# A change to a kernel

A Trainium2 kernel in raw Bass. Each change is traced through the code before it is run; then its result is given, and at the end why.

## The inputs

From the reference program:

~~~python
D_MODEL = 1024
BATCH = 1
SEQ = 512
DEPTH = 2
HEAD_DIM = 64
A_HEADS = 6
A_PATTERNS = ((128, 1), (512, 4), (2048, 16))
B_HEADS = 6
C_Q_HEADS = 6
C_KV_HEADS = 2
C_GROUP = C_Q_HEADS // C_KV_HEADS
C_WINDOW = 128
N_BRANCHES = 3
A_WIDTH = A_HEADS * HEAD_DIM
B_WIDTH = B_HEADS * HEAD_DIM
C_Q_WIDTH = C_Q_HEADS * HEAD_DIM
C_KV_WIDTH = C_KV_HEADS * HEAD_DIM
IN_SIZES = (A_WIDTH, A_WIDTH, A_WIDTH, B_WIDTH, B_WIDTH, B_WIDTH, B_HEADS,
            C_Q_WIDTH, C_KV_WIDTH, C_KV_WIDTH, N_BRANCHES * D_MODEL)
IN_COLS = sum(IN_SIZES)
BLOCK = 128
ROPE_THETA = 10000.0
RMS_EPS = 1e-6
NEG_INF = -1e30
PEER_HEADS = 8
PEER_DK = 256
PEER_DK_HALF = PEER_DK // 2
N_KEYS = 128
N_EXPERTS = N_KEYS * N_KEYS
PEER_TOPK = 16
PEER_CHUNK = 128
kernel_name = "hybrid_dilated_fox_swasink_peer"
_drawn_inputs = setup_inputs
def setup_inputs(seed: int = 0) -> dict:
    key = jax.random.key(seed)
    ks = jax.random.split(key, 18)
    f32 = jnp.float32
    def nrm(k, shape, scale):
        return jax.random.normal(k, shape, f32) * scale
    return {
        "x": nrm(ks[0], (BATCH, SEQ, D_MODEL), 1.0),
        "positions": jnp.broadcast_to(jnp.arange(SEQ, dtype=jnp.int32), (BATCH, SEQ)),
        "norm1_g": 1.0 + nrm(ks[1], (DEPTH, D_MODEL), 0.05),
        "w_in": nrm(ks[2], (DEPTH, D_MODEL, IN_COLS), D_MODEL ** -0.5),
        "b_forget": 2.0 + nrm(ks[3], (DEPTH, B_HEADS), 0.5),
        "sinks": nrm(ks[4], (DEPTH, C_Q_HEADS), 0.5),
        "b_gate": nrm(ks[5], (DEPTH, N_BRANCHES, D_MODEL), 0.1),
        "w_br_a": nrm(ks[6], (DEPTH, A_WIDTH, D_MODEL), A_WIDTH ** -0.5),
        "w_br_b": nrm(ks[7], (DEPTH, B_WIDTH, D_MODEL), B_WIDTH ** -0.5),
        "w_br_c": nrm(ks[8], (DEPTH, C_Q_WIDTH, D_MODEL), C_Q_WIDTH ** -0.5),
        "w_out": nrm(ks[9], (DEPTH, D_MODEL, D_MODEL), D_MODEL ** -0.5),
        "norm2_g": 1.0 + nrm(ks[10], (DEPTH, D_MODEL), 0.05),
        "peer_wq": nrm(ks[11], (DEPTH, D_MODEL, PEER_HEADS * PEER_DK), D_MODEL ** -0.5),
        "peer_k1": nrm(ks[12], (DEPTH, N_KEYS, PEER_DK_HALF), PEER_DK_HALF ** -0.5),
        "peer_k2": nrm(ks[13], (DEPTH, N_KEYS, PEER_DK_HALF), PEER_DK_HALF ** -0.5),
        "peer_u": nrm(ks[14], (DEPTH, N_EXPERTS, D_MODEL), D_MODEL ** -0.5),
        "peer_v": nrm(ks[15], (DEPTH, N_EXPERTS, D_MODEL), PEER_HEADS ** -0.5),
        "final_g": 1.0 + nrm(ks[16], (D_MODEL,), 0.05),
    }
def setup_inputs(seed=0):
    import zlib
    import numpy as np
    out = dict(_drawn_inputs(seed))
    spreads = {}
    factors = {'sinks': 5.131}
    for name, (base, spread) in spreads.items():
        noise = np.random.default_rng([zlib.crc32(name.encode()), seed]).standard_normal(out[name].shape)
        drawn = base * np.exp(spread * noise) if base else spread * noise
        out[name] = __import__('jax').numpy.asarray(drawn.astype(out[name].dtype))
    for name, factor in factors.items():
        out[name] = (out[name] * factor).astype(out[name].dtype)
    return out
~~~

## The kernel

This version passes the check below. Parts that the changes do not touch are left out, as marked.

~~~python
from contextlib import ExitStack
import numpy as np
import concourse.bass as bass
from concourse import mybir
ALU = mybir.AluOpType
ACT = mybir.ActivationFunctionType
F32 = mybir.dt.float32
F32R = mybir.dt.float32r
I32 = mybir.dt.int32
U32 = mybir.dt.uint32
AX = mybir.AxisListType
P = 128
T, D = 512, 1024
NT, NK = T // P, D // P
DH = 64
HEADS = 6
HP = HEADS // 2
TOPK = 16
PH = 8
# ... lines 20 to 22 left out
CW = 2048
KV_CHUNKS, KV_COLS = 2, 4 * DH
KVW = NK // 2 * KV_COLS
PROJ_CHUNKS, PROJ_PARTS, PROJ_COLS = 4, 2, 454
F_COL, QA_COL, VA_COL = 0, 2 * HEADS, 2 * HEADS + 5 * P
OUT_PARTS = 2
EARLY, EARLY_CHUNKS = 4, 2
C_ATT, C_MRG, C_OUT, C_WQ, C_U, C_V = KV_CHUNKS + HP * PROJ_CHUNKS, NK * 3, 4, PH, 64, 64
P_MRG = C_ATT // 2
P_OUT = P_MRG + C_MRG // 2
P_WQ = P_OUT + C_OUT // 2
P_U = P_WQ + C_WQ // 2
P_V = P_U + C_U // 2
# ... lines 36 to 50 left out
FILLED = SLOTS - 1
PROJ_GROUPS = PROJ_CHUNKS * NT * NK // 2
# ... lines 53 to 60 left out
FIND_STEPS = 14
# ... lines 62 to 67 left out
E = 32
TU = TD - E
KQ = P // E
E_TILE, E_ROWS = NDT - 1, slice(P - E, P)
G_RING, G_PER_STEP, G_TOK = 4, 3, 4
GROUPS = TU // G_TOK
G_STEPS = -(-GROUPS // G_PER_STEP)
G_SHORT = G_STEPS * G_PER_STEP - GROUPS
J_G = FIND_STEPS // 2
J_TAIL = J_G + G_STEPS // 2
# ... lines 78 to 80 left out
V_LOADS, I_PER_LOAD = 16, 8
V_CHUNKS = C_V // V_LOADS
NR = 7
ROW_OPS = 2 * (E + P)
U_ROW_OPS = E + P
ROWS_IN_G, TAIL_STEPS = 96, C_U - FIND_STEPS - G_STEPS
# ... lines 87 to 95 stand in the diff
    return st * G_PER_STEP + b - G_SHORT
# ... lines 97 to 102 stand in the diff
ACT_PAIRS = (C_U - KEPT) // 2
TWO_PI = 2 * np.pi
ROUND = 1.5 * 2.0 ** 23
PI_PARTS = (6.28125, 0.00193500518798828125, TWO_PI - 6.28125 - 0.00193500518798828125)
PI_BELOW = float(np.nextafter(np.float32(np.pi), np.float32(0)))
def wait_alone(eng, sem, value, passed):
    eng.wait_ge(sem, value)
    eng.sem_inc(passed, 1)
class Count:
    def __init__(self, sem):
        self.sem, self.n = sem, 0
# ... lines 114 to 117 left out
class Chain:
    def __init__(self, eng, sem, before, per, passed=None):
        self.eng, self.sem, self.before, self.per, self.n = eng, sem, before, per, 0
# ... lines 121 to 128 left out
    def end(self):
        assert self.n == self.per, (self.n, self.per)
def bc(ap, axis, n):
    ap = ap.unsqueeze(axis)
    shape = list(ap.shape)
    shape[axis] = n
    return ap.broadcast_to(shape)
# ... lines 136 to 144 left out
def build(nc, a, out):
    DEPTH = a["bgate"].shape[1]
    act_d = nc.dram_tensor("act_d", (C_U, P, 2 * TU), F32, kind="Internal").ap()
    gate_d = nc.dram_tensor("gate_d", (SLICES, P, P * SLICE), F32, kind="Internal").ap()
    with ExitStack() as ctx:
        def sb(name, shape, dt=F32, to=ctx):
# ... lines 151 to 157 stand in the diff
        hi = [sb(f"hi{s}", [P, CW], F32R) for s in range(2)]
        lo = [sb(f"lo{s}", [P, CW], F32R) for s in range(2)]
        ident, iota = sb("ident_sb", [P, P]), sb("iota_sb", [P, P])
        spread = sb("spread_sb", [P, P])
        mask = {0: sb("mask_a", [P, T]), 1: sb("mask_b", [P, T]), 2: sb("mask_c", [P, 2 * P])}
        select = sb("select_sb", [P, 2, P], F32R)
        norm_g = sb("norm_g", [P, 2 * DEPTH, NK])
        final_g = raw[1][:, 0:D]
# ... lines 166 to 172 left out
        zero_r = sb("zero_r", [P, T], F32R)
# ... lines 174 to 177 left out
        oT_hi = sb("oT_hi", [P, HP * BRANCHES, T], F32R, mixer)
        oT_lo = sb("oT_lo", [P, HP * BRANCHES, T], F32R, mixer)
# ... lines 180 to 204 left out
        x_row = sb("x_row", [P, D])
        ids = sb("ids", [P, P], U32)
        act_row, g_row, w_row = sb("act_row", [P, P]), sb("g_row", [P, P]), sb("w_row", [P, P])
        ids_e = sb("ids_e", [P, E], U32)
        act_e, g_e, w_e = sb("act_e", [P, E]), sb("g_e", [P, E]), sb("w_e", [P, E])
# ... lines 210 to 226 left out
        x_e = y_e = rows[:, NR]
# ... lines 228 to 240 left out
        dve_passed, pool_passed, sp_passed, act_passed = (
            sem(n) for n in ("dve_passed", "pool_passed", "sp_passed", "act_passed"))
        raw_in = [sem(f"raw_in{s}") for s in range(2)]
        hi_done, lo_done, w_used = sem("hi_done"), sem("lo_done"), sem("w_used")
        hi0_done, lo0_done = sem("hi0_done"), sem("lo0_done")
# ... lines 246 to 258 left out
        gate_ps, br_ps, sig_done, gated, acc_link, mg_hi_done, mg_lo_done, out_ps = (
            sem(n) for n in ("gate_ps", "br_ps", "sig_done", "gated", "acc_link", "mg_hi_done", "mg_lo_done", "out_ps"))
        q_ev, sc_ps, sc_ev = sem("q_ev"), sem("sc_ps"), sem("sc_ev")
        topk_link, look_link, shift_ready, exp_ready, idx_done, g_done, idx_ps, idx_ev = (
            sem(n) for n in ("topk_link", "look_link", "shift_ready", "exp_ready", "idx_done", "g_done", "idx_ps", "idx_ev"))
# ... lines 264 to 269 stand in the diff
        oh_act_link, oh_act_done = sem("oh_act_link"), sem("oh_act_done")
        rows_in = [sem(f"rows_in{r}") for r in range(NR)]
        act_out = [sem(f"act_out{s}") for s in range(2)]
        oh_done, g_ps, g_ev = sem("oh_done"), sem("g_ps"), sem("g_ev")
        gate_out = [sem(f"gate_out{s}") for s in range(2)]
# ... lines 275 to 279 left out
        CR = 2
# ... lines 281 to 286 left out
        block = ctx.enter_context(nc.Block())
# ... lines 288 to 290 left out
        def _(sp):
            for tt in X_TILES[0]:
                sp.dma_start(h[:, tt], a["x"][:, tt]).then_inc(x_in[tt], 16)
            def load_raw(p, s):
                sp.wait_ge(lo_done, 2 * p + s + 1)
                sp.dma_start(raw[s][:], a["stream"][2 * p + s]).then_inc(raw_in[s], 16)
            for l in range(DEPTH):
# ... lines 298 to 303 left out
                def load_gates(v, slot, part):
                    first = V_LOADS - 1 if isinstance(v, int) and v == 0 else v - 1
# ... lines 306 to 321 left out
                for s in range(KV_CHUNKS):
                    sp.wait_ge(lo_done, 2 * lp + s + 1)
                    sp.dma_start(raw[s][:, 0:KVW], a["stream"][2 * lp + s, :, 0:KVW]).then_inc(raw_in[s], 16)
# ... lines 325 to 327 left out
                wait_alone(sp, g_ev, GROUPS * (l + 1) + G_RING, sp_passed)
# ... lines 329 to 332 left out
                wait_alone(sp, g_ps, GROUPS * (l + 1) + G_RING, sp_passed)
# ... lines 334 to 344 left out
            sp.wait_ge(lo_done, 2 * DEPTH * PAIRS + CR)
# ... lines 346 to 351 left out
        def _(pool):
# ... lines 353 to 357 left out
            for l in range(DEPTH):
# ... lines 359 to 364 left out
                def split_lo(p, s):
                    pool.wait_ge(hi_done, 2 * p + s + 1)
                    pool.tensor_tensor(lo[s][:], raw[s][:], hi[s][:].bitcast(F32), ALU.subtract).then_inc(lo_done, 1)
                wait_alone(pool, out_ps, OUT_PARTS * (NT - 1) * l + 1, pool_passed)
                pool.dma_start(x_row[:], a["norm_rows"][l]).then_inc(norm_in, 16)
                wait_alone(pool, lo_done, 2 * (lp + P_WQ) + 1 + CR, pool_passed)
# ... lines 371 to 374 left out
                for c in HALVED:
                    s = c % 2
                    for i in range(2):
                        half = slice(i * HALF, (i + 1) * HALF)
                        if i == 0:
                            pool.wait_ge(hi0_done, len(HALVED) * l + c - 1)
                        else:
                            pool.wait_ge(hi_done, 2 * (lp + P_U) + c + 1)
# ... lines 383 to 389 stand in the diff
                    which = ids_e[:, k:k + 1] if k < E else ids[:, k - E:k - E + 1]
# ... lines 391 to 396 stand in the diff
                act.wait_ge(raw_in[s], 16 * p + 16)
                act.wait_ge(w_used, 2 * p + s + 1)
                act.activation(hi[s][:, 0:n], raw[s][:, 0:n], ACT.Copy).then_inc(hi_done, 1)
            def ahead(p, s, n=CW):
                split_hi(p + s, 1 - s, n)
            def tile(tt):
                return slice(tt * P, tt * P + P)
            for dst, src in ident_loads:
                act.dma_start(dst[:], src).then_inc(ident_in, 16)
            act.sem_inc(q_ev, CR)
            act.sem_inc(sc_ev, CR)
# ... lines 408 to 410 left out
            act.sem_inc(g_ev, G_RING)
# ... lines 412 to 423 left out
            def x_split_hi(q):
                for k in range(NK):
                    act.wait_ge(x_ps, NK * q + k + 1)
                    act.activation(xT_hi[:, k], ps[k][:], ACT.Copy, scale=norm_g[:, q, k:k + 1]).then_inc(x_hi, 1)
            for l in range(DEPTH):
# ... lines 429 to 444 left out
                act.wait_ge(w_used, 2 * lp + KV_CHUNKS + CR)
# ... lines 446 to 450 left out
                def proj_evict(b, r, tt):
# ... lines 452 to 455 left out
                    else:
                        act.wait_ge(w_used, 2 * (lp + KV_CHUNKS // 2 + (b - l * HP) * (PROJ_CHUNKS // 2) + r) + 2 + CR)
                    act.activation(proj[:, tt, r * PROJ_COLS:(r + 1) * PROJ_COLS],
                                   ps[PROJ_BANK + tt][:, 0:PROJ_COLS], ACT.Copy).then_inc(proj_ev, 1)
# ... lines 460 to 472 left out
                act.activation(cum[:], fg[:, 1], ACT.Copy).then_inc(cum_hi, 1)
                def attention(hp, last):
                    b = l * HP + hp
                    for x in (1, 3, 5):
                        act.wait_ge(heads_ps, 6 * b + x + 1)
                        act.activation(kT[TRANSPOSED[x][1]][:], ps[HB[x]][:], ACT.Copy).then_inc(heads_act, 1)
                    for w in range(NW + 1):
# ... lines 480 to 492 left out
                        for hh in range(2 if w > 0 else 0):
# ... lines 494 to 498 left out
                            act.activation(pT[:, hh, 0:nk], ps[TURN_BANK][:, 0:nk], ACT.Copy).then_inc(pt_done, 1)
# ... lines 500 to 507 left out
                def tasks(hp, w, last):
                    if last and w in LAST_HI_AT:
# ... lines 510 to 515 left out
                        if i == 1:
                            done.then_inc(hi_done, 1)
# ... lines 518 to 520 left out
                def o_hi_split(b, hp, g):
                    act.wait_ge(pv_done, NW * b + NT * g + NT + 1)
                    act.activation(oT_hi[:, bass.ds(hp * 3 + STEPS[NT * g][0], 1), :].rearrange("p o t -> p (o t)"),
                                   ps[O_BANK][:], ACT.Copy).then_inc(o_hi, 1)
# ... lines 525 to 527 left out
                for M in range(C_MRG):
# ... lines 529 to 531 left out
                    if M < EARLY:
                        act.wait_ge(w_used, 2 * (lp + P_MRG) + M // 2 + 1 + CR)
# ... lines 534 to 538 left out
                    if br == 2:
                        act.wait_ge(acc_link, 2 * (l * NK + cb) + 2)
                        act.activation(mg_hi[:, cb], acc[:], ACT.Copy).then_inc(mg_hi_done, 1)
# ... lines 542 to 545 left out
                def q_evac(n, s):
                    act.wait_ge(w_used, 2 * (lp + P_WQ) + n + 1 + CR)
# ... lines 548 to 551 left out
                def s_evac(n, s):
                    act.wait_ge(sc_ps, l * PH + n + 1 + CR)
# ... lines 554 to 568 left out
                def gelu(j, s, which, kept=False):
                    k, dst = l * C_U + 2 * j + s, act_k if kept else act_s
                    if which == 0:
                        act.wait_ge(u0_ps, k + 1)
                        if kept:
                            wait_alone(act, g_ps, GROUPS * (l + 1) + G_RING, act_passed)
# ... lines 575 to 578 left out
                    else:
                        act.wait_ge(w_used, 2 * (lp + P_U + j) + s + 1 + CR)
                        act.activation(dst[:, s, 1, 0:TU], ps[1][:, 0:TU], ACT.Gelu).then_inc(gelu1, 1)
                def store_act(j, s):
                    wait_alone(act, gelu0, l * C_U + 2 * j + s + 2, act_passed)
                    act.wait_ge(gelu1, l * C_U + 2 * j + s + 2)
                    act.dma_start(act_d[2 * j + s], act_s[:, s].rearrange("p i t -> p (i t)")).then_inc(act_out[s], 16)
                def hi_half(c, i):
                    s, half = c % 2, slice(i * HALF, (i + 1) * HALF)
                    act.wait_ge(raw_in[s], 16 * (lp + P_U + c // 2) + 16)
                    if i == 0:
                        act.wait_ge(u0_ps, l * C_U + c - 1)
                    else:
                        act.wait_ge(w_used, 2 * (lp + P_U) + c + 1)
                    act.activation(hi[s][:, half], raw[s][:, half], ACT.Copy).then_inc(hi_done if i else hi0_done, 1)
                for st in range(FIND_STEPS):
                    if st + 1 not in HALVED:
                        ahead(lp + P_U + st // 2, st % 2)
                    if st == EXP_STEP:
                        act.wait_ge(shift_ready, l + 1)
                        act.dma_start(x_e[E_ROWS], a["norm_rows"][l, E_ROWS]).then_inc(norm_e_in, 16)
# ... lines 600 to 604 left out
                    for tt in IDX_AT.get(st, ()):
# ... lines 606 to 608 left out
                        act.activation(gT[:, tile(tt)], ps[2 + tt][:, 2 * P:3 * P], ACT.Copy).then_inc(idx_ev, 1)
                    store_act(st // 2, st % 2)
                def g_evac(q):
                    w, sl = q // PER_SLICE // 2, q // PER_SLICE % 2
                    act.wait_ge(g_ps, l * GROUPS + q + 1 + G_RING)
                    if q % PER_SLICE == 0 and not w == l == 0:
                        act.wait_ge(gate_out[sl], 16 * (l * ((SLICES + 1 - sl) // 2) + w))
                    src = ps[4 + q % G_RING][:].rearrange("p (t i) -> p i t", t=G_TOK)
                    dst = gate_s[:, sl, :, q % PER_SLICE * G_TOK:(q % PER_SLICE + 1) * G_TOK]
                    act.activation(dst, src, ACT.Copy).then_inc(g_ev, 1)
                def store_gates(w):
                    act.wait_ge(g_ev, l * GROUPS + (w + 1) * PER_SLICE + G_RING)
                    act.dma_start(gate_d[w], gate_s[:, w % 2].rearrange("p i t -> p (i t)")).then_inc(gate_out[w % 2], 16)
                def onehots(q, n):
                    slot = q % G_RING
# ... lines 624 to 630 left out
                                   bias=one[:, 0:1]).then_inc(oh_act_done, 1)
                wait_alone(act, idx_ev, NDT * (l + 1) + 1, act_passed)
                for st in range(G_STEPS):
                    j, s = J_G + st // 2, st % 2
                    ahead(lp + P_U + j, s)
# ... lines 636 to 643 stand in the diff
                        if b < 2:
                            gelu(j, s, b)
                        if q >= 0:
                            g_evac(q)
# ... lines 648 to 651 left out
                def weights_hi(k, s):
                    act.wait_ge(prod_done, l * C_V + k + 1)
                    act.wait_ge(w_used, 2 * (lp + P_V) + k + 1)
                    act.activation(w_hi[:, s], acts_of(k, s), ACT.Copy).then_inc(w_hi_done, 1)
                def tail_steps(j):
                    for s in range(2):
                        ahead(lp + P_U + j, s)
# ... lines 659 to 663 left out
                for c in range(KEPT):
                    j, s = ACT_PAIRS + c // 2, c % 2
                    ahead(lp + P_U + j, s)
# ... lines 667 to 677 left out
                act.wait_ge(row_done, ROW_OPS * l + U_ROW_OPS)
                act.activation(w_row[:], act_row[:], ACT.Gelu).then_inc(row_gelu, 1)
# ... lines 680 to 684 left out
                for x in range(0, NK, 2):
                    act.wait_ge(v_ps, NK * l + x + 1)
                    act.activation(yT[:, V_BLOCKS[x]], ps[V_BLOCKS[x]][:, 0:TU], ACT.Copy).then_inc(yT_act, 1)
                squares(2 * l + 2)
        @block.vector
        def _(dve):
            def split_lo(p, s, n=CW):
                dve.wait_ge(hi_done, 2 * p + s + 1)
                dve.tensor_tensor(lo[s][:, 0:n], raw[s][:, 0:n], hi[s][:, 0:n].bitcast(F32), ALU.subtract).then_inc(lo_done, 1)
            def ahead(p, s, n=CW):
                split_lo(p + s, 1 - s, n)
            dve.sem_inc(lo_done, CR)
            dve.sem_inc(o_lo, 1)
            dve.sem_inc(gated, CR)
            dve.sem_inc(w_done, CR)
# ... lines 700 to 719 left out
            def row_scale(q, i):
# ... lines 721 to 724 left out
                if q < 2 * DEPTH:
                    dve.tensor_scalar(xs[:, tt], h[:, tt], rstd[:, tt:tt + 1], None, ALU.mult).then_inc(xs_done, 1)
                else:
                    dve.wait_ge(final_in, 16)
                    dve.scalar_tensor_tensor(out=xs[:, tt], in0=h[:, tt], scalar=rstd[:, tt:tt + 1], in1=final_g,
                                             op0=ALU.mult, op1=ALU.mult).then_inc(out_ready, 1)
            def x_split_lo(q):
                for k in range(NK):
                    dve.wait_ge(x_hi, NK * q + k + 1)
                    dve.scalar_tensor_tensor(out=xT_lo[:, k], in0=ps[k][:], scalar=norm_g[:, q, k:k + 1],
                                             in1=xT_hi[:, k].bitcast(F32), op0=ALU.mult, op1=ALU.subtract).then_inc(x_lo, 1)
            def o_split_lo(b, hp, g):
                o = bass.ds(hp * 3 + STEPS[NT * g][0], 1)
                dve.wait_ge(o_hi, NG * b + g + 1)
                dve.tensor_tensor(oT_lo[:, o, :].rearrange("p o t -> p (o t)"), ps[O_BANK][:],
                                  oT_hi[:, o, :].rearrange("p o t -> p (o t)").bitcast(F32),
                                  ALU.subtract).then_inc(o_lo, 1)
            found, looked = Count(topk_link), Count(look_link)
            for l in range(DEPTH):
# ... lines 744 to 750 left out
                if l == 0:
                    dve.tensor_scalar(sink[:], sink[:], -1.0, None, ALU.mult).then_inc(sink_link, 1)
# ... lines 753 to 796 left out
                def attention(hp, last):
# ... lines 798 to 804 left out
                    def maxima(w):
# ... lines 806 to 810 left out
                        for hh in range(2):
# ... lines 812 to 814 left out
                            wait_alone(dve, s_ps, 2 * (NW * b + w) + hh + 1, dve_passed)
                            dve.tensor_tensor_reduce(lg[:, w % 2, hh, 0:nk], ps[hh][:, 0:nk], m, SCALE, -3e38,
                                                     ALU.add, ALU.max, mx[:, u:u + 1]).then_inc(mx_link, 1)
                        dve.wait_ge(mx_link, 2 * (NW * b + w) + 2)
                        if br == 2:
                            den_chain(dve.scalar_tensor_tensor(out=nmx[:, pair], in0=mx[:, pair], scalar=-1.0, in1=nsink,
                                                               op0=ALU.mult, op1=ALU.min))
                            dve.tensor_tensor(esink[:, pair], nmx[:, pair], nsink, ALU.subtract).then_inc(lg_done, 1)
                        else:
                            dve.tensor_scalar(nmx[:, pair], mx[:, pair], -1.0, None, ALU.mult).then_inc(lg_done, 1)
                    def scaled(w):
# ... lines 826 to 832 left out
                        for hh in range(2):
                            u = 2 * w + hh
                            dve.tensor_scalar(lg[:, w % 2, hh, 0:nk], lg[:, w % 2, hh, 0:nk], rden[:, u:u + 1], None,
                                              ALU.mult).then_inc(pn_done, 1)
                    for w in range(NW):
# ... lines 838 to 850 left out
                        if last and w in LAST_LO_AT:
                            c, i = LAST_LO_AT[w]
                            p, s, part = lp + P_MRG + (c + 1) // 2, (c + 1) % 2, slice(i * HALF, (i + 1) * HALF)
                            if i == 0:
                                dve.wait_ge(hi_done, 2 * p + s + 1)
                            done = dve.tensor_tensor(lo[s][:, part], raw[s][:, part], hi[s][:, part].bitcast(F32), ALU.subtract)
                            if i == 1:
                                done.then_inc(lo_done, 1)
# ... lines 859 to 867 left out
                dve.scalar_tensor_tensor(out=cum[:], in0=cum[:].bitcast(F32), scalar=bforget[:, DEPTH:DEPTH + 1], in1=fg[:, 1],
                                         op0=ALU.mult, op1=ALU.add).then_inc(cum_lo, 1)
# ... lines 870 to 872 left out
                for M in range(C_MRG):
# ... lines 874 to 879 left out
                    else:
                        dve.wait_ge(w_used, 2 * (lp + P_MRG) + c + 1 + CR)
                    dst = acc if br == 0 else part
                    dve.tensor_tensor(dst[:], gates[:, M % 2], ps[M % 2][:], ALU.mult).then_inc(gated, 1)
                    dve.wait_ge(gated, l * C_MRG + M + 1 + CR)
                    if br > 0:
                        dve.tensor_tensor(acc[:], acc[:], part[:], ALU.add).then_inc(acc_link, 1)
                        dve.wait_ge(acc_link, 2 * (l * NK + cb) + br)
                    if br == 2:
                        dve.wait_ge(mg_hi_done, l * NK + cb + 1)
                        dve.tensor_tensor(mg_lo[:, cb], acc[:], mg_hi[:, cb].bitcast(F32), ALU.subtract).then_inc(mg_lo_done, 1)
                        dve.wait_ge(mg_lo_done, l * NK + cb + 1)
                for n in range(C_OUT):
                    s = n % 2
                    ahead(lp + P_OUT + n // 2, s)
                    for tt in range(NT if s else 0):
# ... lines 896 to 898 left out
                        else:
                            dve.wait_ge(w_used, 2 * (lp + P_OUT) + n + 1 + CR)
# ... lines 901 to 910 left out
                dve.tensor_tensor(x_row[:], x_row[:], xs[:, ROWED], ALU.mult).then_inc(x_row_done, 1)
# ... lines 912 to 928 left out
                for hd in range(PH):
                    of_head = slice(hd * TOPK, (hd + 1) * TOPK)
                    dve.wait_ge(sc_ev, l * PH + hd + 1 + CR)
# ... lines 932 to 945 left out
                dve.tensor_tensor(g_, s_, bc(s_[:, :, 0], 2, TOPK), ALU.subtract).then_inc(shift_ready, 1)
# ... lines 947 to 960 left out
                def low_half():
                    if next_chunk == HALVED.stop:
                        wait_alone(dve, lo_done, 2 * (lp + P_U) + next_chunk + CR, dve_passed)
# ... lines 964 to 990 left out
                dve.tensor_tensor(g_, g_, bc(g_sum[:], 2, TOPK), ALU.mult).then_inc(g_done, 1)
                dve.wait_ge(idx_done, NT * (l + 1))
                looked(dve.tensor_scalar(idx_t[:, ROWED, 0], idx_t[:, ROWED, 0], P * l, None, ALU.add))
                dve.wait_ge(look_link, looked.n)
                dve.scalar_tensor_tensor(out=ids[:], in0=idx_t[:, ROWED, 0], scalar=P, in1=idx_t[:, ROWED, 1],
                                         op0=ALU.mult, op1=ALU.add).then_inc(ids_done, 1)
                dve.wait_ge(g_done, l + 1)
                dve.tensor_copy(g_row[:], g_t[:, ROWED])
                quarter = lambda kq: slice(kq * E, (kq + 1) * E)
                extra = Chain(dve, e_link, 5 * l, 5)
                for kq in range(KQ):
                    dve.tensor_copy(g_e[quarter(kq)], g_t[E_ROWS, E_TILE, quarter(kq)])
                    part_ids = dve.scalar_tensor_tensor(
                        out=w_e[quarter(kq)], in0=idx_t[E_ROWS, E_TILE, 0, quarter(kq)], scalar=P,
                        in1=idx_t[E_ROWS, E_TILE, 1, quarter(kq)], op0=ALU.mult, op1=ALU.add)
                extra(part_ids)
                dve.tensor_scalar(ids_e[:], w_e[:], P * P * l, None, ALU.add).then_inc(ids_done, 1)
                def extra_tokens():
                    dve.wait_ge(norm_e_in, 16 * (l + 1))
                    extra(dve.scalar_tensor_tensor(out=x_e[E_ROWS], in0=h[E_ROWS, E_TILE], scalar=rstd[E_ROWS, E_TILE:E_TILE + 1],
                                                   in1=x_e[E_ROWS], op0=ALU.mult, op1=ALU.mult))
                    for kq in range(KQ - 1):
                        extra(dve.tensor_copy(x_e[quarter(kq)], x_e[E_ROWS]))
                    extra.end()
                def row_op(n):
                    N, k = ROW_OPS * l + n, (n % U_ROW_OPS - E) % P
# ... lines 1017 to 1026 stand in the diff
                        if n == U_ROW_OPS:
                            dve.wait_ge(e_weighed, l + 1)
                            last = dve.tensor_scalar(y_e, row, w_e[:, k], None, ALU.mult)
                        else:
                            last = dve.scalar_tensor_tensor(out=y_e, in0=row, scalar=w_e[:, k], in1=y_e, op0=ALU.mult, op1=ALU.add)
                    else:
                        dve.wait_ge(row_done, ROW_OPS * l + n)
                        last = dve.scalar_tensor_tensor(out=h[:, ROWED], in0=row, scalar=w_row[:, k], in1=h[:, ROWED],
                                                        op0=ALU.mult, op1=ALU.add)
                    last.then_inc(row_done, 1)
                def weigh_rows():
                    dve.wait_ge(row_gelu, l + 1)
                    dve.tensor_tensor(w_row[:], w_row[:], g_row[:], ALU.mult).then_inc(row_weighed, 1)
                    dve.wait_ge(row_weighed, l + 1)
                wait_alone(dve, idx_ev, NDT * (l + 1) + 1, dve_passed)
                def weigh_step(c):
                    s, k, v = c % 2, l * C_V + c, l * V_LOADS + c // V_CHUNKS
                    if c < KEPT:
                        wait_alone(dve, gelu0, C_U * (l + 1) - KEPT + c + 2, dve_passed)
                        dve.wait_ge(gelu1, C_U * (l + 1) - KEPT + c + 2)
# ... lines 1047 to 1052 left out
                    dve.tensor_tensor(a_, a_, g_in, ALU.mult).then_inc(prod_done, 1)
                def weigh_lo(c):
                    s, k = c % 2, l * C_V + c
                    dve.wait_ge(w_hi_done, k + 1)
                    dve.tensor_tensor(w_lo[:, s], acts_of(c, s), w_hi[:, s].bitcast(F32), ALU.subtract).then_inc(w_done, 1)
                n = 0
                for st in range(C_U - FIND_STEPS):
                    p, s = lp + P_U + J_G + st // 2, st % 2
                    if st == E_WEIGH:
                        dve.wait_ge(e_gelu, l + 1)
                        dve.tensor_tensor(w_e[:], w_e[:], g_e[:], ALU.mult).then_inc(e_weighed, 1)
                    for b in range(G_PER_STEP if st < G_STEPS else 0):
                        q = group(st, b)
                        if q < 0:
                            continue
                        o = onehot[:, q % G_RING]
                        dve.wait_ge(g_ps, l * GROUPS + q + 1)
                        if b not in OH_ACT:
                            dve.tensor_tensor(o[:, :, 1], bc(iota[:], 1, G_TOK), bc(idx2T[:, q * G_TOK:(q + 1) * G_TOK], 2, P),
                                              ALU.is_equal)
                        for r in range(G_TOK):
# ... lines 1074 to 1080 stand in the diff
                        weigh_step(0)
# ... lines 1082 to 1088 stand in the diff
                for c in range(C_V - 1):
                    ahead(lp + P_V + c // 2, c % 2)
                    weigh_step(c + 1)
                    if c == 2 * ROW_PAIR + 2:
                        weigh_rows()
                    end = U_ROW_OPS + min(c + 1, V_ROW_CHUNKS) * V_ROW_OPS // V_ROW_CHUNKS
                    if n < end:
# ... lines 1096 to 1098 left out
                    while n < end:
                        row_op(n)
                        n += 1
                assert n == ROW_OPS
                dve.wait_ge(row_done, ROW_OPS * (l + 1))
# ... lines 1104 to 1106 left out
                for x in range(1, NK, 2):
                    dve.wait_ge(v_ps, NK * l + x + 1)
                    dve.tensor_copy(yT[:, V_BLOCKS[x]], ps[V_BLOCKS[x]][:, 0:TU]).then_inc(yT_dve, 1)
                row_scale(2 * l + 2, 0)
                for tt in range(NDT):
                    dve.wait_ge(y_ps, NDT * l + tt + 1)
                    for nh in range(2):
                        hv = h[:, tt, nh * T:(nh + 1) * T]
# ... lines 1115 to 1119 left out
        def _(pe):
            pe.sem_inc(w_used, CR)
            pe.sem_inc(sc_ps, CR)
            pe.sem_inc(idx_ps, 1)
            pe.sem_inc(g_ps, G_RING)
# ... lines 1125 to 1127 left out
            def take(p, s):
                pe.wait_ge(lo_done, 2 * p + s + 1 + CR)
# ... lines 1130 to 1154 left out
            with pe.Fori(0, DEPTH) as l:
# ... lines 1156 to 1201 left out
                def attention(hp, last):
# ... lines 1203 to 1262 left out
                    def slot(i):
                        if last:
                            gate_groups(early_groups(i), early_groups(i + 1), b)
                        else:
                            first, end = (min(PROJ_GROUPS, -(-PROJ_GROUPS * n // FILLED)) for n in (i, i + 1))
# ... lines 1268 to 1297 left out
                for M in range(C_MRG):
# ... lines 1299 to 1302 left out
                    if M < EARLY:
                        w, first = chunk(s, P, 2 * HP), M % 2 * HP
                    else:
                        w, first = chunk(s, P, NK + HP), NK
# ... lines 1307 to 1316 left out
                for n in range(C_OUT):
# ... lines 1318 to 1320 left out
                    for tt in range(NT):
                        if n == 0 and tt >= 2:
                            pe.wait_ge(gated, C_MRG * (l + 1) + CR + tt - 3)
# ... lines 1324 to 1332 left out
                def queries(j, s, first=False):
# ... lines 1334 to 1336 left out
                    for half in range(2):
                        for k in range(NK):
                            if first:
                                pe.wait_ge(x_lo, NK * (2 * l + 1) + max(k, half) + 1)
                            last = product(ps[2 * s + half][:], at(w, k, tile(half)), at(xT, k), k == 0, k == NK - 1)
                    last.then_inc(w_used, 1)
                def key_scores(j, s):
                    n = l * PH + 2 * j + s
                    pe.wait_ge(q_ev, n + 1 + CR)
                    pe.wait_ge(sc_ev, n + 1)
                    for half in range(2):
                        for tt in range(NT):
                            last = pe.matmul(ps[4 + 2 * s + half][:, tile(tt)], qhT[:, s, half, tile(tt)],
                                             keysT[:, bass.ds(l, 1), half].rearrange("p o n -> p (o n)"),
# ... lines 1351 to 1353 left out
                    for s in range(2):
                        if not (last_pair and s == 1):
                            queries(j + s, 1 - s)
                        key_scores(j, s)
                queries(0, 0, first=True)
# ... lines 1359 to 1370 stand in the diff
                    for kk in range(first, end):
                        last = product(ps[i][:, 0:TU], at(w, i * NK + kk), at(xT, kk, slice(0, TU)), kk == 0, kk == NK - 1)
                    if end == NK:
                        last.then_inc(w_used if i else u0_ps, 1)
                for st in range(FIND_STEPS):
                    for i in range(2):
                        experts(st // 2, st % 2, i, halved=st if st in HALVED else None)
                    for tt in IDX_AT.get(st, ()):
# ... lines 1379 to 1384 left out
                def gates_of(q, slot, by_act):
                    pe.wait_ge(oh_done, q + 1)
                    if by_act is not None:
                        pe.wait_ge(oh_act_done, by_act)
                    pe.wait_ge(g_ev, q + 1)
                    for r in range(G_TOK):
                        o = onehot[:, slot, r]
                        last = pe.matmul(ps[4 + slot][:, tile(r)], o[:, 1], o[:, 0], start=True, stop=True)
                    last.then_inc(g_ps, 1)
                def g_step(st, it=None):
# ... lines 1395 to 1401 stand in the diff
                                from_act = OH_PER_LAYER * l + 2 * ahead + by_act(st, b) if b in OH_ACT else None
                                gates_of(l * GROUPS + G_PER_STEP * ahead + q, q % G_RING, from_act)
                g_step(0)
                with pe.Fori(0, (G_STEPS - 1) // G_RING) as it:
                    for st in range(1, G_RING + 1):
                        g_step(st, it)
                for st in range(1 + (G_STEPS - 1) // G_RING * G_RING, G_STEPS):
                    g_step(st)
# ... lines 1410 to 1420 stand in the diff
                            done = product(ps[d][:, 0:TU], at(v, i * NK + d), at((w_hi, w_lo), s, i),
                                           first and i == 0, last and i == 1)
                        if last:
                            done.then_inc(v_ps, 1)
                    return done
                def v_steps(j, first=False):
                    for s in range(2):
                        take(lp + P_V + j, s)
                        pe.wait_ge(w_done, l * C_V + 2 * j + s + 1 + CR)
                        weighted(s, first and s == 0).then_inc(w_used, 1)
# ... lines 1431 to 1433 left out
                for s in range(2):
                    take(lp + P_V + C_V // 2 - 1, s)
                    pe.wait_ge(w_done, l * C_V + C_V - 1 + s + CR)
# ... lines 1437 to 1446 left out
                for tt in range(NDT):
                    if tt == NDT - 1:
                        pe.wait_ge(row_done, ROW_OPS * l + U_ROW_OPS + E)
# ... lines 1450 to 1477 left out
def layout(x, positions, norm1_g, w_in, b_forget, sinks, b_gate, w_br_a, w_br_b, w_br_c, w_out, norm2_g,
# ... lines 1479 to 1488 left out
    for l in range(depth):
# ... lines 1490 to 1495 left out
        for hp in range(HP):
# ... lines 1497 to 1504 left out
            first = F_COL if hp == 0 else QA_COL
# ... lines 1506 to 1556 left out
~~~

## The check

Each version is built for the chip and then run in the instruction-level simulator with its race detector on. The run must end, and the outputs must be finite and agree with the reference within bounds. A version can fail by a data race, a semaphore race, a deadlock, NaN or inf, wrong values, a read of memory that it has not written, or a refusal by the build. The simulator fills memory that was never written with NaN and refuses most reads of bytes that still belong to an earlier tile.

## Change 1, to the kernel above

~~~diff
--- before.py
+++ after.py
@@ -87,9 +87,9 @@
 V_ROW_OPS = ROW_OPS - U_ROW_OPS
 V_ROW_CHUNKS = C_V - 2
 OH_PER_LAYER = 2 * G_STEPS - G_SHORT + 1
-V_BLOCKS = (2, 3, 4, 5, 6, 7, 0, 1)
+V_BLOCKS = (4, 5, 6, 7, 2, 3, 0, 1)
 ROW_PAIR = 2
-E_GELU, E_WEIGH = 12, 14
+E_GELU, E_WEIGH = 10, 12
 OH_ACT = (1, 2)
 HALF = CW // 2
 def group(st, b):
@@ -97,6 +97,13 @@
 def by_act(st, b):
     return 2 * st + b - G_SHORT + 1
 HALVED = range(2, 9)
+SHARED = range(FIND_STEPS + 1, C_U)
+LO0_PER_LAYER = len(HALVED) + len(SHARED)
+def rows_by(st):
+    if st >= G_STEPS:
+        return ROWS_IN_G + (st + 1 - G_STEPS) * (U_ROW_OPS - ROWS_IN_G) // TAIL_STEPS
+    n = st * ROWS_IN_G // (G_STEPS - 1)
+    return min(n, E) if st <= E_GELU else n
 LOW_HALF_AT = (3, 5, 8, 10, 13)
 GATE_PARTS = 4
 KEPT = V_CHUNKS
@@ -151,7 +158,13 @@
             return to.enter_context(nc.sbuf_tensor(name, shape, dt))
         def sem(name):
             return ctx.enter_context(nc.semaphore(name))
-        ps = [ctx.enter_context(nc.psum_tensor(f"bank{i}", [P, T], F32)) for i in range(8)]
+        def bank(i, shape):
+            return ctx.enter_context(nc.psum_tensor(f"bank{i}", shape, F32))
+        ps = [bank(i, [P, T]) for i in range(2)]
+        x_ps_row = bank("2_3", [P, 2, T])
+        ps += [x_ps_row[:, i] for i in range(2)]
+        ps += [bank(i, [P, T]) for i in range(4, 8)]
+        x_in_ps = x_ps_row[:].rearrange("p b t -> p (b t)")
         h = sb("h", [P, NT, D])
         xT_hi, xT_lo = sb("xT_hi", [P, NK, T], F32R), sb("xT_lo", [P, NK, T], F32R)
         raw = [sb(f"raw{s}", [P, CW]) for s in range(2)]
@@ -264,6 +277,7 @@
         u0_ps, gelu0, gelu1 = sem("u0_ps"), sem("gelu0"), sem("gelu1")
         norm_in, x_row_done, ids_done, row_done = (sem(n) for n in ("norm_in", "x_row_done", "ids_done", "row_done"))
         row_gelu, row_weighed = sem("row_gelu"), sem("row_weighed")
+        x_ps_set = sem("x_ps_set")
         norm_e_in, e_link, e_gelu, e_weighed = (
             sem(n) for n in ("norm_e_in", "e_link", "e_gelu", "e_weighed"))
         v_ps, yT_act, yT_dve = sem("v_ps"), sem("yT_act"), sem("yT_dve")
@@ -383,7 +397,7 @@
                         pool.tensor_tensor(lo[s][:, half], raw[s][:, half], hi[s][:, half].bitcast(F32),
                                            ALU.subtract).then_inc(lo_done if i else lo0_done, 1)
                 wait_alone(pool, ids_done, 2 * l + 2, pool_passed)
-                for n in range(ROW_OPS):
+                def fetch(n):
                     N, k = ROW_OPS * l + n, n % U_ROW_OPS
                     if N >= NR:
                         wait_alone(pool, row_done, N - NR + 1, pool_passed)
@@ -391,6 +405,22 @@
                     pool.indirect_dma_start(rows[:, N % NR], None, a["u_rows" if n < U_ROW_OPS else "v_rows"],
                                             bass.IndirectOffsetOnAxis(which, 0)
                                             ).then_inc(rows_in[N % NR], 16)
+                def second_half(c):
+                    s, half = c % 2, slice(HALF, CW)
+                    pool.wait_ge(lo0_done, LO0_PER_LAYER * l + len(HALVED) + c - FIND_STEPS)
+                    pool.tensor_tensor(lo[s][:, half], raw[s][:, half], hi[s][:, half].bitcast(F32),
+                                       ALU.subtract).then_inc(lo_done, 1)
+                for n in range(NR):
+                    fetch(n)
+                n = NR
+                for c in SHARED:
+                    second_half(c)
+                    while n < rows_by(c - SHARED.start) + NR:
+                        fetch(n)
+                        n += 1
+                while n < ROW_OPS:
+                    fetch(n)
+                    n += 1
         @block.scalar
         def _(act):
             def split_hi(p, s, n=CW):
@@ -636,8 +666,12 @@
                     for b in OH_ACT:
                         if group(st, b) >= 0:
                             onehots(group(st, b), OH_PER_LAYER * l + by_act(st, b))
+                    if st == 0:
+                        act.wait_ge(e_link, 5 * l + 5)
+                        act.activation(x_in_ps, x_e, ACT.Copy).then_inc(x_ps_set, 1)
                     if st == E_GELU:
                         act.wait_ge(row_done, ROW_OPS * l + E)
+                        act.activation(x_in_ps, x_row[:], ACT.Copy).then_inc(x_ps_set, 1)
                         act.activation(w_e[:], act_e[:], ACT.Gelu).then_inc(e_gelu, 1)
                     for b in range(G_PER_STEP):
                         q = group(st, b)
@@ -1017,10 +1051,12 @@
                     k = slice(k, k + 1)
                     row = rows[:, N % NR]
                     dve.wait_ge(rows_in[N % NR], 16 * (N // NR + 1))
+                    if n in (0, E):
+                        dve.wait_ge(x_ps_set, 2 * l + (1 if n == 0 else 2))
                     if n < E:
-                        last = dve.tensor_tensor_reduce(row, row, x_e, 1.0, 0.0, ALU.mult, ALU.add, act_e[:, n:n + 1])
+                        last = dve.tensor_tensor_reduce(row, row, x_in_ps, 1.0, 0.0, ALU.mult, ALU.add, act_e[:, n:n + 1])
                     elif n < U_ROW_OPS:
-                        last = dve.tensor_tensor_reduce(row, row, x_row[:], 1.0, 0.0, ALU.mult, ALU.add, act_row[:, k])
+                        last = dve.tensor_tensor_reduce(row, row, x_in_ps, 1.0, 0.0, ALU.mult, ALU.add, act_row[:, k])
                     elif n < U_ROW_OPS + E:
                         k = slice(n - U_ROW_OPS, n - U_ROW_OPS + 1)
                         dve.wait_ge(row_done, ROW_OPS * l + n)
@@ -1074,7 +1110,14 @@
                             t = slice(q * G_TOK + r, q * G_TOK + r + 1)
                             last = dve.tensor_scalar(o[:, r, 0], iota[:], idx1T[:, t], gT[:, t], ALU.is_equal, ALU.mult)
                         last.then_inc(oh_done, 1)
-                    ahead(p, s)
+                    c = FIND_STEPS + st + 1
+                    if c in SHARED:
+                        dve.wait_ge(hi_done, 2 * (lp + P_U) + c + 1)
+                        half = slice(0, HALF)
+                        dve.tensor_tensor(lo[c % 2][:, half], raw[c % 2][:, half], hi[c % 2][:, half].bitcast(F32),
+                                          ALU.subtract).then_inc(lo0_done, 1)
+                    else:
+                        ahead(p, s)
                     if st == 0:
                         extra_tokens()
                     if st == C_U - FIND_STEPS - 1:
@@ -1082,7 +1125,7 @@
                         row_op(n)
                         n += 1
                         weigh_lo(0)
-                    while n < (st * ROWS_IN_G // (G_STEPS - 1) if st < G_STEPS else ROWS_IN_G + (st + 1 - G_STEPS) * (U_ROW_OPS - ROWS_IN_G) // TAIL_STEPS):
+                    while n < rows_by(st):
                         row_op(n)
                         n += 1
                 assert n == U_ROW_OPS
@@ -1359,12 +1402,14 @@
                 with pe.Fori(0, PH // 2 - 1) as j:
                     q_steps(j, False)
                 q_steps(PH // 2 - 1, True)
-                def experts(j, s, i, first=0, end=NK, halved=None):
+                def experts(j, s, i, first=0, end=NK, halved=None, shared=False):
                     k = l * C_U + 2 * j + s
                     if first == 0:
                         if halved is not None and i == 0:
-                            pe.wait_ge(lo0_done, len(HALVED) * l + halved - 1)
-                        elif halved is not None or i == 0:
+                            pe.wait_ge(lo0_done, LO0_PER_LAYER * l + halved - 1)
+                        elif shared and i == 0:
+                            pe.wait_ge(lo0_done, LO0_PER_LAYER * l + len(HALVED) + 2 * j + s - FIND_STEPS)
+                        elif halved is not None or shared or i == 0:
                             take(lp + P_U + j, s)
                         pe.wait_ge((gelu0, gelu1)[i], k + 1)
                     w = chunk(s, P, 2 * NK)
@@ -1395,7 +1440,7 @@
                     ahead = 0 if it is None else it * G_RING
                     j, s = J_G + st // 2, st % 2
                     for i in range(2):
-                        experts(j if it is None else j + it * (G_RING // 2), s, i)
+                        experts(j if it is None else j + it * (G_RING // 2), s, i, shared=st > 0)
                         for b in range(i, 2 * i + 1):
                             q = group(st, b)
                             if q >= 0:
@@ -1410,11 +1455,13 @@
                 with pe.Fori(J_TAIL, C_U // 2) as j:
                     for s in range(2):
                         for i in range(2):
-                            experts(j, s, i)
+                            experts(j, s, i, shared=True)
                 pe.wait_ge(g_ev, GROUPS * (l + 1) + G_RING)
                 def weighted(s, first=False, last=False):
                     v = chunk(s, P, 2 * NK)
                     for x, d in enumerate(V_BLOCKS):
+                        if first and d == 2:
+                            pe.wait_ge(row_done, ROW_OPS * l + U_ROW_OPS)
                         if first and x >= NK - 2:
                             pe.wait_ge((gelu0, gelu1)[d], C_U * (l + 1) + 1)
                         for i in range(2):
~~~

### Trace

1. The diff, hunk by hunk.
- Constants: `V_BLOCKS` becomes (4,5,6,7,2,3,0,1), and `E_GELU, E_WEIGH` become 10, 12.
- New `SHARED = range(15, 64)`, `LO0_PER_LAYER = 7 + 49 = 56`, and `rows_by`.
- Banks 2 and 3 become one tensor `x_ps_row`, flat view `x_in_ps`. New semaphore `x_ps_set`.
- Pool: `fetch` interleaved with `second_half(c)`, which increments `lo_done`.
- ACT: copies `x_e` (st 0) and `x_row` (st 10) into `x_in_ps`.
- DVE row ops read `x_in_ps`. For chunks in `SHARED`, DVE makes only half 0 of `lo` and increments `lo0_done`; otherwise it calls `ahead(p, s)`.
- PE: `experts` gets `shared`, and `weighted` waits for `row_done` before bank 2.

2. Sizes. The E rows leave a dense part of three tiles, so TU = 352, GROUPS = 88, G_STEPS = 30, G_SHORT = 2, TAIL_STEPS = 20 and U_ROW_OPS = 160. DVE runs st 0..49.

3. Operands. `x_in_ps` is [128, 1024] fp32, two adjacent 2 KiB banks. `tensor_tensor_reduce(row, row, x_in_ps, ...)` has one PSUM input and one SBUF input; the Trainium skill's PSUM page allows VectorE one tensor input from PSUM, and its advanced details say one instruction may read several banks. ACT writes fp32. PE still writes 2 and 3 through `x_ps_row[:, i]`, one bank each. The PSUM total stays 8 banks.

4. Is bank 2 or 3 still in use when ACT writes `x_e`? The index results in `ps[2 + tt]` are evacuated before `wait_alone(act, idx_ev, NDT * (l + 1) + 1, ...)`. During G steps `experts` writes banks 0 and 1 and gates write `4 + slot`. Nothing printed writes 2 or 3 there.

5. Is `x_e` complete? One `extra(part_ids)`, one multiply and three copies make 5, and ACT waits `e_link >= 5 * l + 5`. DVE reaches the multiply and the copies in its st 0 after waiting for `hi_done` of chunk 15. ACT's `ahead(lp + P_U + 7, 0)` gives chunk 15 before its `e_link` wait, so no cycle arises.

6. The second fill. `rows_by(9)` = 29, `rows_by(10)` = min(33, 32) = 32 and `rows_by(11)` = 36. ACT at st 10 waits for row_done of 32 and then copies `x_row`. Row op 32 waits `x_ps_set >= 2 * l + 2`, so no reader sees the bytes change. DVE's st 10 needs chunk 25 of `hi`, issued by ACT earlier in st 10, and gate groups up to 26, which PE makes in step 9 after ACT's st 8. It ends. `E_WEIGH` = 12 comes after the Gelu at 10.

7. Banks 2 and 3 in the V phase. `weighted` takes 4..7 after the full `g_ev` wait. At d == 2 it waits for row_done 160, while DVE has released chunk 0 by `weigh_lo(0)` and then runs row ops 157..159. Those need nothing from this PE instruction, so neither a bank clash nor a deadlock results.

8. `lo0_done` counts. Halved chunk 2 waits for 56l + 1 and chunk 8 for 56l + 7. Shared chunk 15 waits for 56l + 7 + 1 = 56l + 8 in both Pool and PE; chunk 63 waits for 56l + 56. DVE starts these after the wait at `next_chunk == HALVED.stop`, so Pool's seven come first. PE step st 0 is chunk 14, not shared, and takes `lo_done` at i = 0. The halves match: i = 0 uses columns below HALF.

9. Pool progress. At c = 15 + st it fetches n < rows_by(st) + 7, which waits at most for row_done rows_by(st). DVE at st + 1 needs at most four further rows, already within the seven. In the middle, c = 39 is st 24: rows_by = 79, and fetching runs through n = 85. At c = 62, st 47: rows_by = 96 + 57 = 153, so all of rows up to 159 are fetched before `second_half(63)`.

10. Handing `lo_done` from DVE to Pool: chunk 14 is DVE's, chunk 15 Pool's. Pool waits for `lo0_done` of 15, which DVE issues after its own chunk 14 subtraction, with `hi_done` and the chain between. Increments from Pool for 15..63 come from one engine.

11. Handing it back. DVE st 48 has c = 63: it increments `lo0_done` and runs row ops 153..155. St 49 has c = 64, not in `SHARED`, so `ahead(p, s)` with j = 31, s = 1 calls `split_lo` for V chunk 0 (chunk 64, slot 0) and increments `lo_done`. Pool's increment for chunk 63 comes from `second_half(63)`. Does anything put Pool's first?
- `split_lo` waits only for `hi_done` of 64.
- ACT's `split_hi` for 64 waits for `raw_in[0]` and `w_used >= 2 * p + s + 1`; with CR = 2 pre-added this is PE's chunk 62.
- SP's raw load for 64 waits for `lo_done` of 62.
- In ACT's KEPT loop the chunk-64 `ahead` precedes the Gelu of 63.
- Row ops 153..155 use rows fetched before `second_half(63)` (step 9).
None reaches Pool's 63.

12. Consequence. Call the layer's base B, including CR. After 62, `lo_done` is B + 63. PE's `take` of chunk 63 at i = 1 waits for B + 64, and either Pool's 63 or DVE's 64 can supply it. If DVE's comes first, PE reads `lo[1][:, HALF:]` before Pool writes it. SP's load of chunk 65 into `raw[1]` waits for the same B + 64 and could overwrite what Pool still reads. The earlier Pool-to-DVE handover has `wait_alone(dve, lo_done, 2 * (lp + P_U) + next_chunk + CR, dve_passed)`; here the hunk shows `else: ahead(p, s)` with no wait in front, and the following `weigh_step(0)`, `row_op` and `weigh_lo(0)` come after. Part of ACT's KEPT loop is left out and is not relied on beyond the printed `ahead` order.

13. Weighing. The PSUM copies, row schedule, counts and bank reuse close. The open place is the Pool-to-DVE handover of `lo_done` at chunks 63/64. Typical timing likely delivers Pool's increment first, so values may come out right, but no semaphore orders it and the detector is on. A semaphore race is the forecast; the data race on `lo[1]` and `raw[1]` follows from it.

Verdict before the run: it fails with a semaphore race (chance of passing: 13 in 100).

### Result

The version failed with a semaphore race.

~~~text
SemaphoreRace: DVE (I-11968) increments semaphore 114:lo_done from 116 to 117 and is not ordered after SP (I-121)'s wait for it >= 116, which can be met by Pool (I-1925) (incremented it to 116) and also by this update: on hardware the wait may pass after either.
~~~

## Trying a fix

Steps 11 and 12 found this: with B = 52 in layer 0, 116 is Pool's `lo_done` for chunk 63, 117 is DVE's for chunk 64, and SP's wait guards the load of chunk 65. DVE must wait for Pool's increment, as at `HALVED.stop`.

~~~diff
--- before.py
+++ after.py
@@ -1118,4 +1118,5 @@
                                           ALU.subtract).then_inc(lo0_done, 1)
                     else:
+                        wait_alone(dve, lo_done, 2 * (lp + P_U) + C_U + CR, dve_passed)
                         ahead(p, s)
                     if st == 0:
~~~

The new wait asks for 2 * 25 + 64 + 2 = 116 in layer 0, so the increment to 117 follows the one that SP and PE counted. Pool's chunk 63 needs only `lo0_done` from DVE's st 48 and rows whose `row_done` wait is at most 153, reached at st 47, so no cycle arises. The opposite handover at chunks 14 and 15 is ordered through `lo0_done`. A hidden fault in left-out lines remains the main risk. Chance of passing: 84 in 100.

The patched version passed the check.

The run confirms that the wait at `st` 49 ends the race and adds no deadlock; the patched version was not run on a chip. The fault is cured: DVE's increment for chunk 64 now comes after Pool's increment for chunk 63, which the waits of SP and PE count. Given up is the overlap of DVE's subtraction for chunk 64 with Pool's `second_half(63)`. The forecast's ordering of chunks 14 and 15 rests partly on left-out lines that make chunk 14.

## Why change 1 failed

An increment that a wait did not count is safe when it is ordered after the wait, or after the increments that the wait counted. This rule for a wait for at least a count decides the case, and the race message applies it. Before the change DVE made chunks 15 to 64 itself through `ahead(p, s)`, so its queue order kept the increments apart.

A chip could be harmed: the code lets SP overwrite `raw[1]` while Pool reads it, and lets PE's `take` of chunk 63 pass with `lo[1]` unfinished. How often that would happen was not measured.

The trace in hindsight. The forecast was right. Step 11 decided it, by finding nothing that puts Pool's increment for 63 before DVE's for 64; step 12 named the wait for B + 64 and the SP load of chunk 65. Steps 2, 4 and 10 rest partly on left-out lines: the value of `NDT`, the users of banks 2 and 3, and who makes chunk 14. The pass of the patched version shows no further fault in the simulator for the PSUM copies, the `lo0_done` counts and the row schedule. The data race that step 12 adds on `lo[1]` and `raw[1]` has the same origin, and the patched version's wait removes it.

To carry over. When a change gives a range of increments on a shared counting semaphore to another engine, check both ends of the range. At each end, the next engine's increment must be ordered after every wait that it could wrongly meet, or after the increments that this wait counts. A wait for the other engine's last increment is one way to get that order; an order that already runs through other semaphores, as at chunks 14 and 15, is enough too.
